# A change to a kernel

A Trainium2 kernel in raw Bass. Each change is traced through the code before it is run; then its result is given, and at the end why.

## The inputs

From the reference program:

~~~python
D_MODEL = 1024
BATCH = 1
SEQ = 512
DEPTH = 1
DEC_BATCH = 8
DEC_SEQ = 4
PAST_LEN = 4096
PAGE_SIZE = 128
H_RET = 4
DK_RET = D_MODEL // H_RET
DV_RET = 2 * DK_RET
D_RET_QK = H_RET * DK_RET
D_RET_V = H_RET * DV_RET
RET_CHUNK = 128
ROPE_BASE = 10000.0
GN_EPS = 1e-5
D_RNN = 1536
RNN_BLOCK = 128
N_RNN_BLOCKS = D_RNN // RNN_BLOCK
CONV_W = 4
LRU_C = 8.0
D_FF = -(-8 * D_MODEL // (3 * 256)) * 256
RMS_EPS = 1e-6
IN_WIDTHS = (D_RET_QK, D_RET_QK, D_RET_V, D_RET_V, D_RNN, D_RNN)
N_IN = sum(IN_WIDTHS)
SPLITS = tuple(int(s) for s in np.cumsum(IN_WIDTHS)[:-1])
kernel_name = "retnet_rglru_parallel_gated_decoder_step"
~~~

The reference program's inputs, by name, type and shape:

~~~text
x_prompt: float32 [1, 512, 1024]
x_sample: float32 [8, 4, 1024]
state_ret: float32 [1, 8, 4, 256, 512]
state_rnn_h: float32 [1, 8, 1536]
state_rnn_conv: float32 [1, 8, 3, 1536]
c_prompt: float32 [1, 1024]
c_sample: float32 [8, 1024]
w_ada: float32 [1, 1024, 6144]
b_ada: float32 [1, 6144]
norm_pre_mix: float32 [1, 1024]
norm_post_mix: float32 [1, 1024]
norm_pre_ffn: float32 [1, 1024]
norm_post_ffn: float32 [1, 1024]
w_in: float32 [1, 1024, 9216]
ret_gn_w: float32 [1, 2048]
w_br_ret: float32 [1, 2048, 1024]
conv_w: float32 [1, 4, 1536]
conv_b: float32 [1, 1536]
w_rg_a: float32 [1, 12, 128, 128]
b_rg_a: float32 [1, 1536]
w_rg_x: float32 [1, 12, 128, 128]
b_rg_x: float32 [1, 1536]
lru_param: float32 [1, 1536]
w_br_rnn: float32 [1, 1536, 1024]
w_mgate: float32 [1, 1024, 2048]
b_mgate: float32 [1, 2048]
w_out: float32 [1, 1024, 1024]
w_ffn_in: float32 [1, 1024, 5632]
w_ffn_out: float32 [1, 2816, 1024]
~~~

## The kernel

This version passes the check below. Parts that the changes do not touch are left out, as marked.

~~~python
from contextlib import ExitStack
import math
import numpy as np
import concourse.bass as bass
from concourse import mybir
ALU = mybir.AluOpType
ACT = mybir.ActivationFunctionType
F32 = mybir.dt.float32
F32R = mybir.dt.float32r
P = 128
D = 1024
KD = D // P
SEQ = 512
NB = 8
TS = 4
NS = NB * TS
T = SEQ + NS
HALF = T // 2
NSEQ = 1 + NB
PAST = 4096
H = 4
DK = 256
DV = 512
DR = 1536
NR = DR // P
# ... lines 26 to 29 left out
GN_EPS = 1e-5
RMS_EPS = 1e-6
# ... lines 32 to 43 stand in the diff
                  ("cross", H * NS)):
# ... lines 45 to 50 stand in the diff
ADA_EARLY = 3
RING = 3
AHEAD = 2
# ... lines 54 to 60 stand in the diff
    return float(np.float32(1.0) - np.float32(2.0) ** np.float32(-5.0 - h))
class Plan:
    def __init__(self):
        self.slabs = []
        self.slab = {}
# ... lines 66 to 73 left out
        self.bank = {}
# ... lines 75 to 79 left out
        self.slab[key] = len(self.slabs)
# ... lines 81 to 98 left out
        for side, key in enumerate(keys):
# ... lines 100 to 106 left out
        self.bank[key] = (b, self.uses[b])
# ... lines 108 to 111 left out
LAST_PARTS = (slice(0, 352), slice(352, T))
HELD = tuple(range(KD - RING, KD))
EARLY = 3
# ... lines 115 to 117 left out
FIRST = 4
PAIRS = NF - FIRST
PRODUCTS = 7
BLOCK = KD // 2 * P
def retention_units(h):
    after = {("v", 0): [], ("v", 1): ["tv0"], ("v", 2): ["tv1"], ("v", 3): ["tv2"], ("k", 0): ["tv3", "tvs"],
             ("q", 0): ["tk"]}
# ... lines 125 to 136 left out
    tiles = [("v", e) for e in range(ET)] + [("k", 0), ("k", 1), ("q", 0), ("q", 1)]
# ... lines 138 to 142 left out
def later_slabs(m, part):
    first = 4 * m + 2 * part
# ... lines 145 to 156 left out
    pl = Plan()
# ... lines 158 to 170 left out
        for half in range(2):
            bank(("mu", h, half))
    def var(h):
        for half in range(2):
# ... lines 175 to 220 left out
        after = retention_units(h)
# ... lines 222 to 248 left out
    for name, m, half in held:
        pl.step((name, m, "w", 0), (name, m, half))
    for key in (("post", 0), ("pre2", 0), ("post", 1), ("pre2", 1)):
        bank(key)
    for half in range(2):
# ... lines 254 to 260 left out
    pl.banks_before = list(pl.uses)
    for m in range(KD - 1):
        pl.whole(("fo", m), 3, FO_PARTS)
    last = ("fo", KD - 1)
# ... lines 265 to 270 left out
    for half in range(2):
# ... lines 272 to 293 left out
def hybrid_layer_kernel(nc, w, out):
    pl = make_plan()
    def val(table, key):
        at, n = table[key]
        return slice(at, at + n)
    with ExitStack() as top:
        def sem(name):
            return top.enter_context(nc.semaphore(name))
        def sb(ctx, name, shape, dt=F32):
            return ctx.enter_context(nc.sbuf_tensor(name, shape, dt))
        ps = top.enter_context(nc.psum_tensor("ps", [P, 8, 512], F32))
# ... lines 305 to 312 left out
        vec = sb(top, "vec", [P, NVEC])
        con = sb(top, "con", [P, NCON])
        mod = sb(top, "mod", [P, 48, NSEQ])
        scale2 = sb(top, "scale2", [P, KD, NSEQ])
        gate1 = sb(top, "gate1", [P, KD, NSEQ])
        gate2 = sb(top, "gate2", [P, KD, NSEQ])
        eps_rms = sb(top, "eps_rms", [P, 1])
# ... lines 320 to 390 left out
        norm = ExitStack()
        mo = sb(norm, "mo", [P, KD, T])
# ... lines 393 to 398 stand in the diff
        s13_raw = sb(ffn, "s13_raw", [P, 2, 2, BLOCK])
        a_tmp = sb(ffn, "a_tmp", [P, 2, T])
        early = ExitStack()
        sb(early, "first_a_hi", [P, EARLY * T])
        early_hi = sb(early, "early_hi", [P, 2 * EARLY, COLS], F32R)
        early_raw0 = sb(early, "early_raw0", [P, 4, COLS])
        sb(early, "first_a_lo", [P, (NF + EARLY) * T - EARLY * T - (2 * EARLY + 4) * COLS])
# ... lines 406 to 412 left out
        a22_raw = a_mem[:, 1, NF - 2, 0:BLOCK]
        x1_sq = early_raw0[:, 0:3, :].rearrange("p s c -> p (s c)")[:, 0:KD * HALF].rearrange("p (k t) -> p k t", k=KD)
# ... lines 415 to 421 stand in the diff
        raw_in = [sem(f"raw_in{i}") for i in range(RAW)]
        early_in = [sem(f"early_in{i}") for i in range(2 * EARLY)]
# ... lines 424 to 440 left out
                                                                        "norm_summed"))
        rs_ready, x_scaled = sem("rs_ready"), sem("x_scaled")
# ... lines 443 to 448 stand in the diff
        hist_ready, tails_saved = sem("hist_ready"), sem("tails_saved")
        xc_ready, u_ready, e_ready, su_ready = sem("xc_ready"), sem("u_ready"), sem("e_ready"), sem("su_ready")
# ... lines 451 to 464 left out
        y_normed, y_added = sem("y_normed"), sem("y_added")
# ... lines 466 to 473 left out
        def ccol(name, i=0, n=None, rows=P):
            a, k = CON[name]
            n = k if n is None else n
            return con[0:rows, a + i:a + i + n]
# ... lines 478 to 505 left out
        def block_columns(w, h, name, k):
            if name == "A22":
                at = HALF + k % 2 * P
                return h[:, k // 2, at:at + P]
            slab, side = {"A11": (0, 0), "A12": (0, 1), "S1": (1, 0), "S3": (1, 1), "S2": (2, 0), "S4": (2, 1)}[name]
            at = side * BLOCK + k * P
            return w[:, place_of(slab), at:at + P]
        def x_block(h, x, name):
            src, part, half = {"B11": (h, 0, 0), "B21": (h, 1, 0), "B22": (h, 1, 1), "XC": (x, 0, 0), "XB": (x, 0, 1),
# ... lines 515 to 518 left out
        def product_banks(p):
            if p % 2:
                return 4, 5, 6
            first, second = (2 * (pl.tile[(name, FIRST - 1)] % 2) for name in ("fg", "fu"))
            return first, first + 1, second
        def products_until(p, n):
            return PRODUCTS * p + n
        def a_count(n):
# ... lines 527 to 532 stand in the diff
            kind, n = pl.place[i]
            if kind == "early":
                return early_hi[:, n, :], early_lo[:, n, :], None
            r = pl.ringed.index(i)
# ... lines 537 to 545 left out
        def wait_full(eng, key):
            b, u = pl.bank[key]
            eng.wait_ge(bank_full[b], u + 1)
        def freed(key):
            b, u = pl.bank[key]
            return bank_free[b], u + 1
        def wait_freed(eng, key):
            eng.wait_ge(*freed(key))
# ... lines 554 to 559 left out
        def states_stored(eng):
            for i in range(STATES):
                eng.wait_ge(s_stored[i], 16 * len(range(i, H * NB, STATES)))
# ... lines 563 to 576 left out
        def scores(j):
            at = sum(SEQ - i * P for i in range(j))
# ... lines 579 to 584 left out
        class Own:
            def __init__(self, eng, step):
                self.eng, self.step, self.count = eng, step, {}
            def done(self, ins, signal=None, value=None, wait=True):
                signal = self.step if signal is None else signal
                ins.then_inc(signal, 1)
                if value is None:
                    value = self.count[id(signal)] = self.count.get(id(signal), 0) + 1
                if wait:
                    self.eng.wait_ge(signal, value)
        block = top.enter_context(nc.Block())
        @block.sync
        def _(sp):
# ... lines 598 to 609 left out
            def load_to(s):
                while nxt[0] <= s and nxt[0] < len(pl.slabs):
                    i = nxt[0]
                    key, cols = pl.slabs[i]
                    place, loaded, _, last = raw_slab(i)
                    if last is not None:
                        sp.wait_ge(lo_ready, last + 1)
                    sp.dma_start(place[:, 0:cols], slab_source(w, key)).then_inc(loaded, 16)
# ... lines 618 to 632 stand in the diff
            sp.dma_start(rg_w[:], w["w_rg"]).then_inc(rg_in, 16)
            def recurrences_done():
# ... lines 635 to 638 left out
            load_to(pl.slab[("bn", 1, "w", 0)])
# ... lines 640 to 656 left out
            sp.dma_start(xr_[:], w["x"]).then_inc(xres_in, 16)
            load_to(pl.slab[("fu", EARLY, "w", 0)])
            sp.wait_ge(x1_ready, 2 * KD)
            sp.dma_start(out["y"], xr_[:]).then_inc(x1_stored, 16)
# ... lines 661 to 686 left out
            cols = LAST_PARTS[1]
            sp.dma_start(xr_[:, :, cols], out["y"][:, :, cols]).then_inc(xres_in, 16)
            load_to(len(pl.slabs) - 1)
            for i, ks in enumerate(LAST_TILES):
                sp.wait_ge(y_done, i + 1)
                sp.dma_start(out["y"][:, ks, cols], xr_[:, ks, cols]).then_inc(stored, 16)
            sp.wait_ge(stored, 16 * (1 + len(LAST_TILES)))
        @block.tensor
        def _(pe):
# ... lines 696 to 699 left out
            def three_passes(dst, s, wcol, x_hi, x_lo, first, last):
                hi, lo, _ = parts_of(s)
# ... lines 702 to 707 left out
            def part_passes(dst, s, wcol, x_hi, x_lo, cols, first, last):
                hi, lo, _ = parts_of(s)
# ... lines 710 to 744 left out
            def modulation(bank, k, slab, last):
                for g in range(GROUPS):
                    mm = nc.tensor.matmul(ps[g * ROWS:(g + 1) * ROWS, bank, 0:ADA_COLS], c_rows[:, k, :],
                                          slab[:, g * ADA_COLS:(g + 1) * ADA_COLS], start=k == 0, stop=k == KD - 1,
                                          skip_group_check=True)
                mm.then_inc(last, 1)
            def ada_turn(rows, dst, signal):
                for j in range(ADA_COLS // P):
                    mm = nc.tensor.transpose(dst[:, j * P:(j + 1) * P], rows[:, j * P:(j + 1) * P], ccol("ident"))
                mm.then_inc(signal, 1)
            def add_squares(half, ks):
                if ks[0] == 0:
                    take_bank(("pre2", half))
# ... lines 758 to 771 stand in the diff
                for half in range(2):
                    mm = nc.tensor.matmul(ps[:, 6 + half, 0:HALF], ccol("ones"),
                                          sq_in[:, k, half * HALF:(half + 1) * HALF],
# ... lines 775 to 805 left out
            first_tiles("gr", range(KD // 2))
            for name in ("xr", "gr"):
                first_tiles(name, range(KD // 2, KD))
            def recurrent_gates(n):
                if n == 0:
                    pe.wait_ge(rg_in, 16)
                pe.wait_ge(xc_ready, n + 1)
                for g, name in enumerate(("r", "i")):
                    dst, full = take_pair((name, n))
# ... lines 815 to 817 left out
                    mm.then_inc(full, 1)
            def turn_later(b):
                pe.wait_ge(*pair_freed(("ad", b)))
                dst, full = take_pair(("adt", b))
# ... lines 822 to 856 left out
            def total(keys, src, ready, value):
                pe.wait_ge(ready, value)
                for half, key in enumerate(keys):
                    dst, full = take_bank(key)
                    nc.tensor.matmul(dst[:, 0:HALF], ccol("ones"), src[:, half * HALF:(half + 1) * HALF],
                                     start=True, stop=True).then_inc(full, 1)
# ... lines 863 to 866 left out
            def turn_v(h, e):
                wait_took(pe, ("v", h, e))
                dst, full = take_bank(("tv", h, e))
                for j in range(JT):
                    mm = nc.tensor.transpose(dst[:, j * P:(j + 1) * P], vf[:, e % 2, j * P:(j + 1) * P], ccol("ident"))
# ... lines 872 to 875 left out
                    mm = nc.tensor.transpose(dst[0:3 * NS, d * P:(d + 1) * P], src[:, d, :], ccol("ident"))
# ... lines 877 to 914 left out
            def final_state(h):
                for half in range(2):
                    wait_freed(pe, ("tk", h, half))
                for d in range(2):
                    dst, full = take_bank(("fs", h, d))
# ... lines 920 to 923 left out
            def cross(h, pair):
# ... lines 925 to 931 left out
                for b in (2 * pair, 2 * pair + 1):
                    u = h * NB + b
                    for d in range(2):
                        g = 2 * (b % 2) + d
                        nc.tensor.matmul(ps[g * NS:(g + 1) * NS, 7, :], q_st[:, d, NS * b:NS * (b + 1)],
                                         state[:, u % STATES, d, :], start=pair == 0, stop=pair == NB // 2 - 1 and g > 0,
                                         skip_group_check=True)
                if pair == NB // 2 - 1:
                    within_samples(h)
            def sample(h, b):
# ... lines 942 to 945 left out
                for d in range(2):
                    dst, full = take_bank(("sn", h, b, d))
# ... lines 948 to 950 left out
            def within_samples(h):
                wait_freed(pe, ("scs", h))
                wait_freed(pe, ("tvs", h))
                nc.tensor.matmul(ps[0:NS, 7, :], pms[:, :], v_raw[0:NS, :], start=False, stop=True,
                                 skip_group_check=True).then_inc(bank_full[7], 1)
            def turn_outputs(h):
                wait_freed(pe, ("os7", h))
                dst, full = take_bank(("os", h))
                for e in range(ET):
                    mm = nc.tensor.transpose(dst[:, e * P:(e + 1) * P], os_tok[:, e * P:(e + 1) * P], ccol("ident"))
                mm.then_inc(full, 1)
# ... lines 962 to 1009 left out
            def half_step(key, k):
                return part_passes(out_half(key), pl.slab[(key[0], key[1], "w", 0)], k * P, h_hi[:, k, :], h_lo[:, k, :],
                                   cols_of(key[2]), k == 0, k == KD - 1)
            for i, key in enumerate(held_halves()):
# ... lines 1014 to 1024 stand in the diff
                    for key in both:
                        claim_half(key)
                    for k in range(KD):
                        if (half, n, k) == (0, EARLY - 1, 0):
# ... lines 1029 to 1034 stand in the diff
                            mm = half_step(key, k)
                            if k == KD - 1:
                                mm.then_inc(multiplied, 1)
            for n in range(EARLY, FIRST):
                project(("fg", n), [KD], h_hi, h_lo)
                project(("fu", n), [KD], h_hi, h_lo)
            def product(bank, block, name, add=False):
# ... lines 1042 to 1082 left out
            last = ("fo", KD - 1)
            claim(last)
            for half in range(2):
                k = 0
                for i, n in enumerate(FO_PARTS):
                    s = pl.slab[(*last, "w", i)]
                    pe.wait_ge(lo_ready, s + 1)
                    for j in range(n):
                        mm = part_passes(out_part(half), s, j * P, a_hi[:, k, :], a_lo[:, k, :], LAST_PARTS[half], k == 0,
# ... lines 1092 to 1107 stand in the diff
            do = own.done
            nxt = [0]
            A = nc.scalar.activation
            def split_to(s):
                while nxt[0] <= s and nxt[0] < len(pl.slabs):
                    i = nxt[0]
                    cols = pl.slabs[i][1]
                    src, loaded, value, _ = raw_slab(i)
                    act.wait_ge(loaded, value)
                    hi, _, last = parts_of(i)
                    if last is not None:
                        act.wait_ge(multiplied, pl.slab_end[last])
                    if last_plain < i <= last_plain + RING:
                        act.wait_ge(product_done, products_until(PAIRS - 1, 4 + i - last_plain - 1))
                    A(hi[:, 0:cols], src[:, 0:cols], ACT.Copy).then_inc(hi_ready, 1)
# ... lines 1123 to 1128 left out
            def hi_of_first(part):
                act.wait_ge(samples_ready, part + 1)
                for k in range(part * KD // 2, (part + 1) * KD // 2):
                    if k % 2:
                        x = x_in[:, k, 0:SEQ]
                        do(A(x, x, ACT.Identity, scale=scale1[:, k, 0:1], bias=mod[:, k, 0:1]))
# ... lines 1135 to 1146 stand in the diff
                    do(A(sq_in[:, k, :], x_in[:, k, :], ACT.Square), sq_ready, wait=False)
            square_input(0)
            act.wait_ge(vec_in, 16)
            act.wait_ge(rows_clear, 1)
            do(A(csil, vec[:, val(VEC, "c")].rearrange("p (k c) -> p k c", k=KD), ACT.Sigmoid), sig_c, wait=False)
            do(A(tiny[:, 0, 0:NR], vec[:, val(VEC, "lru")], ACT.Abs))
            do(A(tiny[:, 1, 0:NR], tiny[:, 0, 0:NR], ACT.Exp, scale=-1.0), lru_e, wait=False)
# ... lines 1154 to 1159 left out
            for b in range(FIRST_BLOCKS):
                act.wait_ge(block_done, KD * (b + 1))
                do(A(ada_row0[:, b, :], ps[:, (2, 7)[b], 0:ADA_COLS], ACT.Copy), row_ready, wait=False)
# ... lines 1163 to 1178 left out
            def roots(tiles):
                for n in tiles:
                    do(A(ee[:, n % 2, :], rr[:, n % 2, :], ACT.Exp, scale=c2n[:, n:n + 1]), e_ready, wait=False)
                for n in tiles:
                    do(A(su[:, n % 2, :], uu[:, n % 2, :], ACT.Sqrt), su_ready, wait=False)
            def modulation_rows(b):
                act.wait_ge(late_used, KD * (b - FIRST_BLOCKS + 1))
                if b > FIRST_BLOCKS:
# ... lines 1187 to 1192 stand in the diff
                    act.wait_ge(xc_ready, n - 1)
                    act.wait_ge(tails_saved, n - 1)
# ... lines 1195 to 1198 left out
                do(A(halves(xc[:, n % 2, :]), t, ACT.Identity, scale=vcol("conv_w", 4 * n + 3), bias=vcol("conv_b", n)),
                   wait=False)
                do(A(xp[:, n % 2, 3:3 + HALF], t[:, 0, :], ACT.Copy), wait=False)
                do(A(xp[:, n % 2, 3 + HALF:3 + SEQ], t[:, 1, 0:SEQ - HALF], ACT.Copy), wait=False)
# ... lines 1203 to 1210 left out
                wait_tile(act, ("gr", n))
                do(A(halves(gelu[:, n % 3, :]), out_tile(("gr", n)), ACT.Gelu_apprx_tanh), *took(("gr", n)), wait=False)
# ... lines 1213 to 1229 left out
            def turned(key, dst, src, **kw):
                wait_full(act, key)
                do(A(dst, src, ACT.Copy, **kw), *freed(key), wait=False)
# ... lines 1233 to 1245 left out
            def unit(h, name):
# ... lines 1247 to 1253 left out
                elif name == "tk":
# ... lines 1255 to 1257 left out
                    for half in range(2):
                        wait_full(act, ("tk", h, half))
                        do(A(k_tok[:, 2 * half, :], spare(("tk", h, half))[:, 0:DK], ACT.Copy,
                             scale=ccol("kdec", 2 * half * H + h, 1)), wait=False)
                        turned(("tk", h, half), k_tok[:, 2 * half + 1, :], spare(("tk", h, half))[:, DK:2 * DK],
                               scale=ccol("kdec", (2 * half + 1) * H + h, 1))
# ... lines 1264 to 1314 left out
            def gated(name, m, gate, added):
# ... lines 1316 to 1319 left out
                do(A(halves(sqn[:, m % 2, :]), t, ACT.Square), sq_ready, wait=False)
                do(A(mo[:, m, 0:HALF], t[:, 0, :], ACT.Copy, scale=gate[:, m, 0:1]), wait=False)
                do(A(mo[:, m, HALF:SEQ], t[:, 1, 0:SEQ - HALF], ACT.Copy, scale=gate[:, m, 0:1]), wait=False)
                do(A(mo[:, m, SEQ:T], t[:, 1, SEQ - HALF:HALF], ACT.Copy), *took((name, m)), wait=False)
            def gated_half(name, m, half, t, gate, added, read):
                wait_tile(act, (name, m, half))
                act.wait_ge(sq_added, added)
                do(A(sqn[:, m % 2, cols_of(half)], t, ACT.Square), sq_ready, wait=False)
                if half == 0:
                    do(A(mo[:, m, 0:HALF], t, ACT.Copy, scale=gate[:, m, 0:1]), *read, wait=False)
                    return
                do(A(mo[:, m, HALF:SEQ], t[:, 0:SEQ - HALF], ACT.Copy, scale=gate[:, m, 0:1]), wait=False)
                do(A(mo[:, m, SEQ:T], t[:, SEQ - HALF:HALF], ACT.Copy), *read, wait=False)
# ... lines 1333 to 1339 left out
            def square_of_sum(half, k):
                act.wait_ge(x1_ready, KD * half + k + 1)
                do(A(x1_sq[:, k, :], xr_[:, k, cols_of(half)], ACT.Square), xsq_ready, wait=False)
            def hi_of_second(half, k):
                act.wait_ge(h_scaled, KD * half + k + 1)
                do(A(h_hi[:, k, prompt_of(half)], mo[:, k, prompt_of(half)], ACT.Identity, bias=mod[:, 3 * KD + k, 0:1]),
                   h_hi_ready, wait=False)
            def keep(half):
                at = prompt_of(half)
                for k in range(KD):
                    act.wait_ge(h_ready, KD * (1 + half) + k + 1)
                    do(A(mo[:, k, at], mo[:, k, at], ACT.Identity, bias=mod[:, 3 * KD + k, 0:1]), h_kept, wait=False)
            def silu_half(n, half):
                wait_tile(act, ("fg", n, half))
                if n >= 2:
                    act.wait_ge(a_ready, EARLY * half + n - 1)
                do(A(a_tmp[:, n % 2, cols_of(half)], out_half(("fg", n, half)), ACT.Silu), half_gated, wait=False)
            act.wait_ge(mix_ready, KD)
            states_stored(act)
            for m in range(KD - len(HELD)):
                split_to(pl.slab[("wo", m + 2, "w", 0)])
                gated("wo", m, gate1, max(m - 2, 1) if m >= 2 else 0)
# ... lines 1362 to 1376 stand in the diff
            keep(0)
# ... lines 1378 to 1384 stand in the diff
            def plain_ahead(key):
                split_to(min(pl.slab[(*key, "w", 0)] + AHEAD, last_plain))
            def hi_of_sum(i):
                act.wait_ge(x_summed, i + 1)
                name = ("XC", "XB", "XA", "XD")[i]
                do(A(x_block(None, x_hi, name), x_block(None, mo, name), ACT.Copy), x_hi_ready, wait=False)
# ... lines 1391 to 1400 left out
            def hi_of_blocks(p, slab):
# ... lines 1402 to 1416 left out
                elif slab < 3:
                    act.wait_ge(multiplied, pl.slab_end[pl.ringed[pl.ringed.index(last_plain) + 1 + slab - RING]])
# ... lines 1419 to 1421 left out
            def copy_part(p, i, product):
# ... lines 1423 to 1425 left out
                q, _, t = product_banks(p)
                do(A(copied(i), ps[:, t if i == 1 else q, 0:HALF], ACT.Copy), part_copied, wait=False)
# ... lines 1428 to 1433 left out
            for n in range(EARLY, FIRST):
                plain_ahead(("fg", n))
                act.wait_ge(a_ready, EARLY + n - 1 if n >= EARLY + 2 else n + 2)
# ... lines 1437 to 1458 left out
            for m in range(KD - 1):
                ahead(("fo", m), 2)
                gated("fo", m, gate2, KD + max(m - 2, 1) if m >= 2 else 0)
                if m == 0:
                    do(A(sqn[:, 1, 0:1], eps_rms[:, 0:1], ACT.Sqrt), wait=False)
            ahead(("fo", KD - 1), 2)
            last = KD - 1
            for part, cols in enumerate(LAST_PARTS):
                t, end = out_part(part), min(cols.stop, SEQ)
                wait_tile(act, ("fo", last, part))
                act.wait_ge(sq_added, KD + KD - 3)
                do(A(sqn[:, last % 2, cols], t, ACT.Square), sq_ready, wait=False)
                do(A(mo[:, last, cols.start:end], t[:, 0:end - cols.start], ACT.Copy, scale=gate2[:, last, 0:1]),
                   *((None, None) if part else (mo_ready, 2)), wait=False)
# ... lines 1473 to 1479 stand in the diff
            do = own.done
            V = nc.vector
            nxt = [0]
            def split_to(s):
                while nxt[0] <= s and nxt[0] < len(pl.slabs):
                    i = nxt[0]
                    cols = pl.slabs[i][1]
                    dve.wait_ge(hi_ready, i + 1)
                    hi, lo, _ = parts_of(i)
# ... lines 1489 to 1496 left out
            def all_samples(x):
                return x[:, :, SEQ:T].rearrange("p k (b t) -> p k b t", t=TS)
            def for_samples(vals):
                return vals[:, :, 1:NSEQ].unsqueeze(3).to_broadcast([P, KD, NB, TS])
            def lo_of_input(first, x, k):
                dve.wait_ge(h_hi_ready, first + k + 1)
# ... lines 1503 to 1518 left out
            def add_bias(tile, src, g, n):
                per = ADA_COLS // P
                bias = vcol("b_ada", tile, per * n).rearrange("p (g j) -> p g j", j=per)
# ... lines 1522 to 1528 left out
            def first_input(part):
                ks = slice(part * KD // 2, (part + 1) * KD // 2)
                dve.wait_ge(turned0, part + 1)
# ... lines 1532 to 1557 left out
                    do(V.scalar_tensor_tensor(c, p[:, j:j + SEQ], vcol("conv_w", 4 * n + j), c, ALU.mult, ALU.add),
                       wait=False)
                    do(V.scalar_tensor_tensor(cs, s[:, :, j:j + TS], vcol("conv_w", 4 * n + j), cs, ALU.mult, ALU.add),
                       xc_ready if j == 2 else None)
# ... lines 1562 to 1576 left out
                do(V.tensor_tensor(h0a[:], first_a, vcol("h0", NB * n, NB), ALU.mult))
# ... lines 1578 to 1614 left out
            do(V.tensor_tensor(gate1[:], mod[:, 2 * KD:3 * KD, :], channels("n_post"), ALU.mult))
            do(V.scalar_tensor_tensor(scale2[:], mod[:, 4 * KD:5 * KD, :], 1.0, channels("n_pre2"), ALU.add, ALU.mult))
            do(V.tensor_tensor(gate2[:], mod[:, 5 * KD:6 * KD, :], channels("n_post2"), ALU.mult))
# ... lines 1618 to 1665 left out
                    do(V.scalar_tensor_tensor(x, x, vcol("gn", ET * h + e), rs_gn, ALU.mult, ALU.mult))
# ... lines 1667 to 1772 left out
            def add_to_norm(ready, m, cols, signal):
                dve.wait_ge(sq_ready, KD + ready)
                a = sqn[:, 0, cols] if m == 1 else rsn[:, cols]
                do(V.tensor_tensor(rsn[:, cols], a, sqn[:, m % 2, cols], ALU.add), signal)
            whole = slice(0, T)
            items = [(m, whole) for m in range(KD - len(HELD))] + [(m, cols_of(half)) for half in range(2) for m in HELD]
# ... lines 1779 to 1803 stand in the diff
                        dve.wait_ge(h_hi_ready, KD * (1 + half) + k)
                        do(V.scalar_tensor_tensor(h_lo[:, k - 1, at], mo[:, k - 1, at], mod[:, 3 * KD + k - 1, 0:1],
                                                  h_hi[:, k - 1, at].bitcast(F32), ALU.add, ALU.subtract), h_ready)
            def product_half(n, half):
                key = ("fu", n, half)
                t = a_tmp[:, n % 2, cols_of(half)]
                dve.wait_ge(half_gated, EARLY * half + n + 1)
# ... lines 1811 to 1813 left out
            for m, cols in items[0:KD - len(HELD)]:
                split_to(pl.slab[("wo", m + 2, "w", 0)])
                if m:
                    add_to_norm(m + 1, m, cols, sq_added)
            split_to(pl.slab[("wo", KD - 1, "w", 0)])
            for m in HELD:
                add_held(0, m)
            split_to(pl.slab[("fu", EARLY - 1, "w", 0)])
# ... lines 1822 to 1837 stand in the diff
                    product_half(0, 0)
            hs2 = mo[:, :, SEQ:T]
# ... lines 1840 to 1847 stand in the diff
            second_input(1, samples_of_second)
            product_half(2, 0)
# ... lines 1850 to 1879 left out
            gate, up = a_tmp[:, 0, :], a_tmp[:, 1, :]
            def first_row(p, half):
                _, s, t = product_banks(p)
# ... lines 1883 to 1889 left out
            def gated_pair(p):
                dve.wait_ge(half_gated, 2 * EARLY + p + 1)
# ... lines 1892 to 1944 left out
            first = len(items)
            for m in range(KD - 1):
                ahead(("fo", m), 2)
                if m:
                    add_to_norm(first + m + 1, m, whole, sq_added)
# ... lines 1950 to 1975 stand in the diff
        def _(pool):
            own = Own(pool, pool_step)
# ... lines 1978 to 1987 left out
            do(G.tensor_scalar(t, vec[:, val(VEC, "lru")], -1.0, 0.0, ALU.mult, ALU.max))
            do(G.tensor_scalar(s, s, 2.0, 0.0, ALU.mult, ALU.add))
            do(G.tensor_tensor(s, s, t, ALU.add))
# ... lines 1991 to 1996 stand in the diff
                pool.wait_ge(u_ready, n + 1)
                do(G.tensor_tensor(ii[:, n % 2, :], ii[:, n % 2, :], xc[:, n % 2, :], ALU.mult), ix_ready, wait=False)
            def last(n):
# ... lines 2000 to 2005 left out
                do(G.tensor_copy(xs[:, n % 2, :, 0:3], vcol("conv_in", NB * 3 * n, NB * 3).rearrange(
                    "p (b j) -> p b j", j=3)), hist_ready)
# ... lines 2008 to 2031 left out
            for h in range(H):
                for e in range(ET):
# ... lines 2034 to 2036 left out
                    do(G.tensor_copy(v3[:, e, :].rearrange("p (r c) -> p r c", r=3),
                                     vf[:, e % 2, SEQ:T].unsqueeze(1).to_broadcast([P, 3, NS])), v3_ready, wait=False)
# ... lines 2039 to 2041 left out
                do(G.tensor_copy(k3[:].rearrange("p d (r c) -> p d r c", r=3),
                                 k_r[:, :, SEQ:T].unsqueeze(2).to_broadcast([P, 2, 3, NS])), k3_ready, wait=False)
                wait_freed(pool, ("tks", h))
                for b in range(NB):
# ... lines 2046 to 2055 left out
                    if STATES <= u + 2 < H * NB:
                        last = u + 2 - STATES
                        pool.wait_ge(s_stored[last % STATES], 16 * (last // STATES + 1))
# ... lines 2059 to 2072 left out
            for k in range(0, KD, 2):
                pool.wait_ge(y_normed, k + 2)
# ... lines 2075 to 2077 left out
def constants():
    con = np.zeros((P, NCON), np.float32)
    def put(name, rows, a):
        at, n = CON[name]
        con[0:rows, at:at + n] = np.asarray(a, np.float64).reshape(rows, n)
    lg = [math.log(gamma(h)) for h in range(H)]
    put("ident", P, np.eye(P))
    put("ones", P, np.ones((P, P)))
    p = np.arange(P)
    ks = DK ** -0.5
    put("kdec", P, [[[ks * math.exp(lg[h] * (SEQ - 1 - j * P - i)) for h in range(H)] for j in range(JT)] for i in p])
    row = np.arange(3 * NS) % NS
    put("kmask", 3 * NS, [[[ks * math.exp(lg[h] * (TS - 1 - r % TS)) * (r // TS == b) for b in range(NB)]
                           for h in range(H)] for r in row])
    put("sdec", NS, [[[ks * math.exp(lg[h] * (i - j)) * (i // TS == j // TS and i >= j) for i in range(NS)]
                      for h in range(H)] for j in range(NS)])
    put("cross", P, [[[math.exp(lg[h] * (i % TS + 1)) for i in range(NS)] for h in range(H)] for _ in p])
# ... lines 2095 to 2102 left out
    kk, mm = w.shape
    return w.reshape(kk // P, P, mm // P, P).transpose(2, 1, 0, 3).reshape(mm // P, P, kk)
def kernel(**inputs):
# ... lines 2106 to 2108 left out
    at = {}
# ... lines 2110 to 2130 left out
    q, k, v, g, xr, gr = (weight_tiles(win[:, a:b]) for a, b in zip(cuts[:-1], cuts[1:]))
# ... lines 2132 to 2148 left out
    arrays, ins, dst = {}, {}, {}
# ... lines 2150 to 2153 left out
    for name, shape in outs.items():
        dst[name] = nc.dram_tensor(f"out_{name}", shape, F32, kind="ExternalOutput").ap()
# ... lines 2156 to 2159 left out
    last = rnn[:, :, 0:9].transpose(2, 1, 0).reshape(NSEQ, DR)
# ... lines 2161 to 2164 left out
~~~

## The check

Each version is built for the chip and then run in the instruction-level simulator with its race detector on. The run must end, and the outputs must be finite and agree with the reference within bounds. A version can fail by a data race, a semaphore race, a deadlock, NaN or inf, wrong values, a read of memory that it has not written, or a refusal by the build. The simulator fills memory that was never written with NaN and refuses most reads of bytes that still belong to an earlier tile.

## Change 1, to the kernel above

~~~diff
--- before.py
+++ after.py
@@ -32,12 +32,14 @@
 GELU_C = 2.0 * math.sqrt(2.0 / math.pi)
 VEC = {}
 _at = 0
-for _name, _n in (("b_ada", 48), ("n_pre", 8), ("n_post", 8), ("n_pre2", 8), ("n_post2", 8), ("gn", 16),
-                  ("conv_w", NR * 4), ("conv_b", NR), ("b_a", NR), ("b_x", NR), ("lru", NR), ("b_ga", 8),
-                  ("b_gb", 8), ("h0", NR * NB), ("conv_in", NR * NB * 3), ("c", KD * NSEQ)):
+for _name, _n in (("b_ada", 48), ("n_pre", 8), ("lru", NR), ("c", KD * NSEQ), ("n_post", 8), ("n_pre2", 8),
+                  ("n_post2", 8), ("gn", 16), ("conv_w", NR * 4), ("conv_b", NR), ("b_a", NR), ("b_x", NR), ("b_ga", 8),
+                  ("b_gb", 8), ("h0", NR * NB), ("conv_in", NR * NB * 3)):
     VEC[_name] = (_at, _n)
     _at += _n
 NVEC = _at
+FIRST_VEC = VEC["n_post"][0]
+GROUPS = 4
 CON = {}
 _at = 0
 for _name, _n in (("ident", P), ("ones", P), ("kdec", JT * H), ("kmask", H * NB), ("sdec", H * NS),
@@ -45,6 +47,7 @@
     CON[_name] = (_at, _n)
     _at += _n
 NCON = _at
+FIRST_CON = CON["kdec"][0]
 RAW = 2
 STATES = 4
 ADA_RING = 13
@@ -54,7 +57,6 @@
 COLS = 1024
 ADA_BLOCKS = 6
 FIRST_BLOCKS = 2
-GROUPS = 4
 ADA_COLS = COLS // GROUPS
 ROWS = 32
 def gamma(h):
@@ -393,6 +395,7 @@
         xr_ = sb(norm, "x_res", [P, KD, T])
         sqn = sb(norm, "sqn", [P, 2, T])
         rsn = sb(norm, "rsn", [P, T])
+        roots_of = sb(norm, "roots_of", [P, 2, (LAST_PARTS[0].stop - LAST_PARTS[0].start) // GROUPS])
         norm.close()
         x_lo = sb(ffn, "x_lo", [P, KD, T], F32R)
         x_hi = sb(ffn, "x_hi", [P, KD, T], F32R)
@@ -415,7 +418,7 @@
         a_hi = sb(ffn, "a_hi", [P, NF, T], F32R)
         a_lo = sb(ffn, "a_lo", [P, NF, T], F32R)
         ffn.close()
-        vec_in, con_in, rg_in = sem("vec_in"), sem("con_in"), sem("rg_in")
+        vec_in, con_in, rest_in, rg_in = sem("vec_in"), sem("con_in"), sem("rest_in"), sem("rg_in")
         x_loaded = [sem(f"x_loaded{i}") for i in range(4)]
         ada_in = [sem(f"ada_in{i}") for i in range(FIRST_BLOCKS * KD)]
         late_in = ada_in[0:ADA_RING]
@@ -443,6 +446,7 @@
         samples_ready = sem("samples_ready")
         mo_ready, half_gated = sem("mo_ready"), sem("half_gated")
         xsq_ready, h_scaled = sem("xsq_ready"), sem("h_scaled")
+        inverted, spread = sem("inverted"), sem("spread")
         modulated, h_hi_ready, h_ready = sem("modulated"), sem("h_hi_ready"), sem("h_ready")
         sig_c, lru_e = sem("sig_c"), sem("lru_e")
         eps_ready, z_ready, c4_ready = sem("eps_ready"), sem("z_ready"), sem("c4_ready")
@@ -527,6 +531,17 @@
             return 2 * EARLY + max(n - EARLY + 1, 0)
         def cols_of(half):
             return slice(half * HALF, (half + 1) * HALF)
+        NORMS = {("post", 0): cols_of(0), ("pre2", 0): cols_of(0), ("post", 1): cols_of(1), ("pre2", 1): cols_of(1),
+                 ("post2", 0): LAST_PARTS[0], ("post2", 1): LAST_PARTS[1]}
+        def number(key):
+            return list(NORMS).index(key)
+        def quarter(key):
+            return (NORMS[key].stop - NORMS[key].start) // GROUPS
+        def quarter_roots(key):
+            return roots_of[:, number(key) % 2, 0:quarter(key)]
+        def one_over_of(key, cols):
+            at = NORMS[key].start
+            return ps[:, 7, cols.start - at:cols.stop - at]
         def prompt_of(half):
             return slice(half * HALF, HALF if half == 0 else SEQ)
         def parts_of(i):
@@ -618,15 +633,18 @@
                     nxt[0] += 1
             def load_x(i):
                 sp.dma_start(x_in[:, 2 * i:2 * i + 2, :], w["x"][:, 2 * i:2 * i + 2, :]).then_inc(x_loaded[i], 16)
-            sp.dma_start(con[:], w["con"]).then_inc(con_in, 16)
+            sp.dma_start(con[:, 0:FIRST_CON], w["con"][:, 0:FIRST_CON]).then_inc(con_in, 16)
             load_x(0)
-            sp.dma_start(vec[:], w["vec"]).then_inc(vec_in, 16)
+            sp.dma_start(vec[:, 0:FIRST_VEC], w["vec"][:, 0:FIRST_VEC]).then_inc(vec_in, 16)
             for i in range(1, 4):
                 load_x(i)
             for n in range(FIRST_BLOCKS * KD):
                 if n == KD:
                     load_to(pl.slab[("xr", 0, "w", 0)])
                 sp.dma_start(ada_raw[:, n, :], w["w_ada"][n // KD, n % KD]).then_inc(ada_in[n], 16)
+            load_to(pl.slab[("gr", 0, "w", 0)])
+            sp.dma_start(vec[:, FIRST_VEC:], w["vec"][:, FIRST_VEC:]).then_inc(rest_in, 16)
+            sp.dma_start(con[:, FIRST_CON:], w["con"][:, FIRST_CON:]).then_inc(rest_in, 16)
             load_to(pl.slab[("gr", 1, "w", 0)])
             sp.wait_ge(h_ready, KD)
             sp.wait_ge(c4_ready, 1)
@@ -758,14 +776,25 @@
                 dst, full = ps[:, pl.bank[("pre2", half)][0], :], bank_full[pl.bank[("pre2", half)][0]]
                 for k in ks:
                     pe.wait_ge(xsq_ready, KD * half + k + 1)
-                    mm = nc.tensor.matmul(dst[:, 0:HALF], ccol("ones"), x1_sq[:, k, :], start=k == 0, stop=k == KD - 1)
+                    mm = quarter_sums(dst, x1_sq[:, k, :], HALF // GROUPS, k == 0, k == KD - 1)
                 if k == KD - 1:
                     mm.then_inc(full, 1)
-            def total_part(key, cols, value):
+            def quarter_sums(dst, x, n, first, last):
+                for g in range(GROUPS):
+                    mm = nc.tensor.matmul(dst[g * ROWS:(g + 1) * ROWS, 0:n], ccol("ones", 0, ROWS), x[:, g * n:(g + 1) * n],
+                                          start=first, stop=last, skip_group_check=True)
+                return mm
+            def total_part(key, value):
                 pe.wait_ge(norm_summed, value)
                 dst, full = take_bank(key)
-                nc.tensor.matmul(dst[:, 0:cols.stop - cols.start], ccol("ones"), rsn[:, cols], start=True,
-                                 stop=True).then_inc(full, 1)
+                quarter_sums(dst, rsn[:, NORMS[key]], quarter(key), True, True).then_inc(full, 1)
+            def spread_factors(key):
+                pe.wait_ge(inverted, number(key) + 1)
+                n = quarter(key)
+                for g in range(GROUPS):
+                    mm = nc.tensor.matmul(ps[:, 7, g * n:(g + 1) * n], ccol("ident", g * ROWS, 1).to_broadcast([P, P]),
+                                          quarter_roots(key), start=True, stop=True, skip_group_check=True)
+                mm.then_inc(spread, 1)
             pe.wait_ge(con_in, 16)
             for k in range(KD):
                 pe.wait_ge(sq_ready, k + 1)
@@ -1014,11 +1043,14 @@
                 claim_half(key)
                 for k in range(KD):
                     if i == len(HELD) and k == KD // 2:
-                        total_part(("post", 0), cols_of(0), 1)
+                        total_part(("post", 0), 1)
+                    if i == len(HELD) and k == KD - 1:
+                        spread_factors(("post", 0))
                     mm = half_step(key, k)
                 mm.then_inc(multiplied, 1)
             add_squares(0, range(KD))
-            total_part(("post", 1), cols_of(1), 2)
+            total_part(("post", 1), 2)
+            spread_factors(("pre2", 0))
             for half in range(2):
                 for n in range(EARLY):
                     both = [(name, n, half) for name in ("fg", "fu")]
@@ -1029,6 +1061,10 @@
                             add_squares(1, range(0, KD - 2))
                         if (half, n, k) == (0, EARLY - 1, 3):
                             add_squares(1, range(KD - 2, KD))
+                        if (half, n, k) == (0, 1, 1):
+                            spread_factors(("post", 1))
+                        if (half, n, k) == (0, EARLY - 1, 5):
+                            spread_factors(("pre2", 1))
                         if n == 0:
                             pe.wait_ge(h_ready, KD * (1 + half) + k + 1)
                         for key in both:
@@ -1092,16 +1128,18 @@
                                          k == NF - 1)
                         k += 1
                         if half and (i, j) == (0, 3):
-                            total_part(("post2", 0), LAST_PARTS[0], 3)
+                            total_part(("post2", 0), 3)
+                        if half and (i, j) == (0, 7):
+                            spread_factors(("post2", 0))
                     if half or i == len(FO_PARTS) - 1:
                         mm.then_inc(multiplied, 1)
             cols = LAST_PARTS[1]
             dst, full = take_bank(("post2", 1))
-            dst = dst[:, 0:cols.stop - cols.start]
             pe.wait_ge(sq_added, 2 * KD - 2)
-            nc.tensor.matmul(dst, ccol("ones"), rsn[:, cols], start=True, stop=False)
+            quarter_sums(dst, rsn[:, cols], quarter(("post2", 1)), True, False)
             pe.wait_ge(sq_ready, SQUARES)
-            nc.tensor.matmul(dst, ccol("ones"), sqn[:, (KD - 1) % 2, cols], start=False, stop=True).then_inc(full, 1)
+            quarter_sums(dst, sqn[:, (KD - 1) % 2, cols], quarter(("post2", 1)), False, True).then_inc(full, 1)
+            spread_factors(("post2", 1))
         @block.scalar
         def _(act):
             own = Own(act, act_step)
@@ -1135,12 +1173,16 @@
                     else:
                         act.wait_ge(modulated, k // 2 + 1)
                     do(A(h_hi[:, k, :], x_in[:, k, :], ACT.Copy), h_hi_ready, wait=False)
-            def std(key, half, dst, n, eps, cols=None):
+            def std(key, half, dst, n, eps):
                 wait_full(act, (*key, half))
                 b = pl.bank[(*key, half)][0]
-                cols = cols_of(half) if cols is None else cols
+                cols = cols_of(half)
                 do(A(dst[:, cols], ps[:, b, 0:cols.stop - cols.start], ACT.Sqrt, bias=eps[:, 0:1], scale=1.0 / n),
                    *freed((*key, half)), wait=False)
+            def roots_of_part(key):
+                wait_full(act, key)
+                do(A(quarter_roots(key), ps[:, pl.bank[key][0], 0:quarter(key)], ACT.Sqrt, bias=eps_rms[:, 0:1],
+                     scale=1.0 / D), *freed(key), wait=False)
             def square_input(i):
                 act.wait_ge(x_loaded[i], 16)
                 for k in (2 * i, 2 * i + 1):
@@ -1187,6 +1229,7 @@
                     wait_pair(act, ("adt", b - 1))
                 do(A(ada_row[:, :], ps[:, 4, 0:ADA_COLS], ACT.Copy), *pair_freed(("ad", b)), wait=False)
             act.wait_ge(h_ready, KD)
+            act.wait_ge(rest_in, 32)
             for n in range(NR):
                 ahead(("xr", n))
                 if n >= 2:
@@ -1362,15 +1405,15 @@
             split_to(pl.slab[("wo", KD - 1, "w", 0)])
             for m in HELD:
                 held_tile(m, 0)
-            std(("post",), 0, rsn, D, eps_rms)
+            roots_of_part(("post", 0))
             split_to(pl.slab[("fu", EARLY - 1, "w", 0)])
             x1 = iter(range(KD))
             for m, n in zip(HELD, (2, 3, 3)):
                 held_tile(m, 1)
                 for _ in range(n):
                     square_of_sum(0, next(x1))
-            std(("pre2",), 0, rsn, D, eps_rms)
-            std(("post",), 1, rsn, D, eps_rms)
+            roots_of_part(("pre2", 0))
+            roots_of_part(("post", 1))
             for k in range(KD):
                 hi_of_second(0, k)
             silu_half(0, 0)
@@ -1378,7 +1421,7 @@
             for k in range(KD):
                 square_of_sum(1, k)
             silu_half(1, 0)
-            std(("pre2",), 1, rsn, D, eps_rms)
+            roots_of_part(("pre2", 1))
             for k in range(KD):
                 hi_of_second(1, k)
             silu_half(2, 0)
@@ -1473,7 +1516,7 @@
                 if part:
                     do(A(mo[:, last, SEQ:T], t[:, SEQ - cols.start:T - cols.start], ACT.Copy), *took(("fo", last)),
                        wait=False)
-                std(("post2",), part, rsn, D, eps_rms, cols)
+                roots_of_part(("post2", part))
         @block.vector
         def _(dve):
             own = Own(dve, dve_step)
@@ -1779,25 +1822,29 @@
             def add_held(half, m):
                 i = items.index((m, cols_of(half)))
                 add_to_norm(i + 1, m, cols_of(half), norm_summed if m == KD - 1 else sq_added)
-            def one_over(key, half):
-                wait_freed(dve, (key, half))
-                r = rsn[:, cols_of(half)]
-                do(V.reciprocal(r, r))
+            def one_over(*key):
+                wait_freed(dve, key)
+                r = quarter_roots(key)
+                do(V.reciprocal(r, r), inverted)
+            def wait_spread(*key):
+                dve.wait_ge(spread, number(key) + 1)
             def add_normed(half, k, signal):
-                y, x, r = (t[:, prompt_of(half)] for t in (mo[:, k, :], xr_[:, k, :], rsn))
-                do(V.tensor_tensor(y, y, r, ALU.mult))
+                y, x = (t[:, prompt_of(half)] for t in (mo[:, k, :], xr_[:, k, :]))
+                do(V.tensor_tensor(y, y, one_over_of(("post", half), prompt_of(half)), ALU.mult))
                 do(V.tensor_tensor(x, x, y, ALU.add), signal, wait=False)
-            def samples_normed(gate):
+            def over_samples(key):
+                return one_over_of(key, slice(SEQ, T)).unsqueeze(1).to_broadcast([P, KD, NS])
+            def samples_normed():
                 y, x = mo[:, :, SEQ:T], xr_[:, :, SEQ:T]
-                do(V.tensor_tensor(all_samples(mo), all_samples(mo), for_samples(gate), ALU.mult))
-                do(V.tensor_tensor(y, y, rsn[:, SEQ:T].unsqueeze(1).to_broadcast([P, KD, NS]), ALU.mult))
+                do(V.tensor_tensor(y, y, over_samples(("post", 1)), ALU.mult))
                 do(V.tensor_tensor(x, x, y, ALU.add))
             def second_input(half, between=None):
                 at = prompt_of(half)
                 for k in range(KD + 1):
                     if k < KD:
-                        do(V.scalar_tensor_tensor(mo[:, k, at], xr_[:, k, at], scale2[:, k, 0:1], rsn[:, at], ALU.mult,
-                                                  ALU.mult), h_scaled, wait=False)
+                        do(V.scalar_tensor_tensor(mo[:, k, at], xr_[:, k, at], scale2[:, k, 0:1],
+                                                  one_over_of(("pre2", half), at), ALU.mult, ALU.mult), h_scaled,
+                           wait=False)
                     if between is not None and k == 1:
                         between()
                     if k:
@@ -1822,16 +1869,20 @@
             dve.wait_ge(xres_in, 16)
             dve.wait_ge(mo_ready, 1)
             one_over("post", 0)
+            wait_spread("post", 0)
             x1 = iter(range(KD))
             for m, n in zip(HELD, (4, 2, 2)):
                 for _ in range(n):
                     add_normed(0, next(x1), x1_ready)
                 add_held(1, m)
             one_over("pre2", 0)
+            wait_spread("pre2", 0)
             second_input(0)
             one_over("post", 1)
             wait_took(dve, pl.half_tile[("wo", KD - 1, 1)][0])
-            samples_normed(gate1)
+            do(V.tensor_tensor(all_samples(mo), all_samples(mo), for_samples(gate1), ALU.mult))
+            wait_spread("post", 1)
+            samples_normed()
             for k in range(KD):
                 add_normed(1, k, x1_ready)
                 if k == KD // 2:
@@ -1840,8 +1891,9 @@
             do(V.tensor_tensor(all_samples(mo), all_samples(xr_), for_samples(scale2), ALU.mult))
             product_half(1, 0)
             one_over("pre2", 1)
+            wait_spread("pre2", 1)
             def samples_of_second():
-                do(V.tensor_tensor(hs2, hs2, rsn[:, SEQ:T].unsqueeze(1).to_broadcast([P, KD, NS]), ALU.mult))
+                do(V.tensor_tensor(hs2, hs2, over_samples(("pre2", 1)), ALU.mult))
                 do(V.tensor_tensor(all_samples(mo), all_samples(mo), for_samples(mod[:, 3 * KD:4 * KD, :]), ALU.add))
                 do(V.tensor_copy(h_hi[:, :, SEQ:T], hs2))
                 do(V.tensor_tensor(h_lo[:, :, SEQ:T], hs2, h_hi[:, :, SEQ:T].bitcast(F32), ALU.subtract))
@@ -1950,26 +2002,24 @@
             ahead(("fo", KD - 1), 2)
             def norm_first(k):
                 y = mo[:, k, LAST_PARTS[0]]
-                do(V.tensor_tensor(y, y, rsn[:, LAST_PARTS[0]], ALU.mult), y_normed, wait=False)
+                do(V.tensor_tensor(y, y, one_over_of(("post2", 0), LAST_PARTS[0]), ALU.mult), y_normed, wait=False)
             def add_last(ks):
                 at = LAST_PARTS[1]
                 y, x = mo[:, ks, at], xr_[:, ks, at]
-                r = rsn[:, at].unsqueeze(1).to_broadcast([P, ks.stop - ks.start, at.stop - at.start])
+                r = one_over_of(("post2", 1), at).unsqueeze(1).to_broadcast([P, ks.stop - ks.start, at.stop - at.start])
                 do(V.tensor_tensor(y, y, r, ALU.mult))
                 do(V.tensor_tensor(x, x, y, ALU.add), y_done, wait=False)
-            def one_over_last(part):
-                wait_freed(dve, ("post2", part))
-                r = rsn[:, LAST_PARTS[part]]
-                do(V.reciprocal(r, r))
             add_to_norm(first + KD, KD - 1, LAST_PARTS[0], norm_summed)
             dve.wait_ge(mo_ready, 2)
-            one_over_last(0)
+            one_over("post2", 0)
+            wait_spread("post2", 0)
             for k in range(KD):
                 norm_first(k)
             wait_took(dve, ("fo", KD - 1))
             do(V.tensor_tensor(all_samples(mo), all_samples(mo), for_samples(gate2), ALU.mult))
             dve.wait_ge(xres_in, 32)
-            one_over_last(1)
+            one_over("post2", 1)
+            wait_spread("post2", 1)
             for ks in LAST_TILES:
                 add_last(ks)
         @block.gpsimd
@@ -1991,6 +2041,7 @@
             do(G.tensor_scalar(c2n[:], s, -8.0, 0.0, ALU.mult, ALU.add))
             do(G.tensor_scalar(c4[:], s, 4.0, 0.0, ALU.mult, ALU.add), c4_ready)
             pool.wait_ge(h_ready, KD)
+            pool.wait_ge(rest_in, 32)
             for i in range(2):
                 do(G.memset(xp[:, i, 0:3], 0.0))
             def inputs(n):
~~~

### Trace

1. The hunks in order.
- `VEC` reordered so b_ada, n_pre, lru, c lead; `FIRST_VEC` and `GROUPS` defined there.
- `FIRST_CON` = start of kdec (ident and ones precede it).
- `roots_of` [P, 2, 88] added at the end of the `norm` stack.
- Semaphores `rest_in`, `inverted`, `spread`.
- Helpers `NORMS`, `number`, `quarter`, `quarter_roots`, `one_over_of` (PSUM bank 7).
- SP: `vec` and `con` loaded in two parts.
- PE: `quarter_sums`, `spread_factors`, and their call sites for post, pre2, post2.
- ACT: `roots_of_part` replaces `std` on `rsn`; `rest_in` wait.
- DVE: `one_over` on quarters, `wait_spread`, factors read from bank 7.
- Pool: `rest_in` wait.

2. Split loads. Both rest DMAs increment `rest_in`, and both readers wait for 32, so an intermediate count cannot satisfy the wait. Before that point the printed readers use `b_ada` (DVE, in `add_bias`), `c` (ACT, after `vec_in`), `lru` (ACT and Pool), and ident and ones; all are in the first parts. ACT waits `rest_in` before the loop that uses conv_w and conv_b; Pool waits before conv_in. DVE has no printed `rest_in` wait but reads conv_w, h0, n_post. Its convolution accumulates into `xc`, first written by ACT's `A(halves(xc...), bias=vcol("conv_b", n))`, which follows ACT's wait. The printed h0 product and the gate1/scale2/gate2 lines stand after that on DVE. The exact DVE wait is left out, but the convolution cannot be ordered without one on ACT.

3. Could SP block before the rest DMAs? `load_to(pl.slab[("gr", 0, "w", 0)])` was already implied by `load_to` of gr 1. Any `lo_ready` wait in it needs early splits, and ACT and Pool wait `rest_in` only after `h_ready` ≥ 8. The slab order is partly left out; the first two slabs fit RAW = 2. No cycle appears.

4. Shapes. HALF = 272, quarter 68; LAST_PARTS give 352/4 = 88 and 192/4 = 48. `roots_of` holds 88. Widest spread: 4·88 = 352 fp32, within one bank of 512. `one_over_of(("post",1), prompt_of(1))` is columns 0:240 and samples are 240:272; post2 part 1 is 0:192.

5. Mathematics. `quarter_sums` puts the partition sum of quarter g on rows 32g..32g+31. Each g is its own quadrant, so start on k = 0 clears only that bank × quadrant, as the Trainium skill's PSUM page states; the four accumulation chains stay independent. ACT takes the root of all 128 rows and DVE inverts them. The spread uses column 32g of the identity broadcast to 128 columns: out[m, n] = roots[32g, n]. That is the right quarter, and all 128 rows of the moving operand are written, so zero times unwritten NaN does not arise. Four starts in bank 7 cover disjoint columns; a start clears bits, not data, so earlier quarters survive.

6. Legality. Each DVE operation reads one tensor from PSUM (`one_over_of`) beside SBUF operands. Matmul outputs start at 0/32/64/96, as `modulation` already does. Pool is not given bank 7. The stationary step of 0 stays within a partition; no printed rule forbids it.

7. Slot reuse in `roots_of`: number % 2 gives 0,1,0,1,0,1. ACT writes slot 0 for post 1 after `wait_full`, which follows PE's `total_part(("post", 1), 2)`, issued after `spread_factors(("post", 0))`. Matmuls finish in program order per the skill's TensorE page, so the old read is over. pre2 1 follows spread pre2 0; post2 0 follows spread post 1; post2 1 follows spread pre2 1. All closed.

8. Bank 7 reuse: does a spread overwrite factors still being read?
- post 0: `add_normed`'s multiply is waited on before `one_over("pre2", 0)` raises `inverted` to 2.
- pre2 0: `second_input` issues `h_scaled` operations with wait=False, but the last `h_lo` step waits `h_hi_ready`, which ACT raises only after `h_scaled`. Then `inverted` becomes 3.
- post 1: waited multiplies, then 4. pre2 1: as pre2 0, and 5 is far later.
- post2 0: `norm_first` uses wait=False on `y_normed`. The next DVE operations are the gate2 multiply and the reciprocal that raises `inverted` to 6. Is `norm_first(7)` surely finished? VectorE is strict FIFO, and its next op starts after the pipe empties. The code also relies on this for one engine: `gated` writes `mo` with three copies and only the last signals `took`. Closed.

9. Bank 7 against other owners. Products use 4, 5, 6 or tile banks `2 * (tile % 2)` and the next, so 0 to 3. Retention uses bank 7 through `within_samples`, and `turn_outputs` makes PE wait for os7 to be freed before wo. Whether `bank(("post", 0))` and its companions can return 7 lies in left-out lines; no printed line shows it.

10. Deadlock, post 0. On held half i = 3, PE totals at k = 4 and spreads at k = 7, waiting `inverted` ≥ 1. DVE needs `norm_summed` 1 earlier (half-0 tiles, i = 0..2), `xres_in`, `mo_ready` 1, and ACT's root. ACT runs `roots_of_part(("post", 0))` after its half-0 tiles, then `split_to` of the early slabs, which DVE's split needs; early places return `last` None, so no `multiplied` wait arises. SP's conditions for the `xr_` load are left out. No need for half 3 is printed.

11. pre2 0 and post 1. PE: add_squares(0), total post 1, spread pre2 0. DVE finishes `add_held(1, m)` before `one_over("pre2", 0)`, so `norm_summed` 2 arrives. Spread post 1 at (0, 1, 1) needs `inverted` 3, after `second_input(0)`, which needs only ACT. `product_half(0, 0)` comes after that spread on DVE; claims for n = 1 need two more half banks, and with four banks 0–3 n = 0 takes two, so product 0 is not required. Then `add_squares(1, ...)` at n = 2 waits squares that ACT makes after `add_normed(1)`. No cycle.

12. pre2 1 and post2. Spread at (0, 2, 5) follows the sums at k = 3; DVE's `product_half(1, 0)` needs n = 1 only. Spread post2 0 at (0, 7) requires FO_PARTS[0] ≥ 8; 22 blocks in three slabs of at most 1024/128 = 8 force some part to be 8, and an 8,7,7 or 8,8,6 split reaches j = 7. The constant is left out. The last spread comes after both sums.

13. Overlay. mo and xr_ take 34816 bytes, as x_lo and x_hi do; sqn and rsn reach 41344 and `roots_of` ends at 42048. `s13_raw` covers 34816 to 43008, so it already covered that stretch and nothing in ffn moves. The roots' last early read (spread pre2 1) precedes `second_input(1)`'s `h_scaled`, the stage where `rsn` was formerly last read. post2 roots come after the products. `rsn` now keeps sums, but `add_to_norm` with m == 1 restarts from `sqn`.

14. Weighing. No printed line yields a fault. The riskiest access is PE's rewrite of bank 7 for post2 1 after `norm_first`, closed by `one_over("post2", 1)` raising `inverted` behind those reads on an in-order engine. Residual doubt sits with the bank assignment in step 9 and the constant in step 12. The forecast is a pass.

Verdict before the run: it passes the check (chance of passing: 77 in 100).

### Result

The version passed the check.

## Why change 1 passed

A near version failed with a data race:

~~~text
PsumBankConflict: PSUM bank conflict (core 0): PE WRITE(ps) and the earlier PE WRITE(ps) both use PSUM bank 7, partitions 0-31, and nothing orders them: the earlier instruction is PE instruction #6594 and engine PE is only synchronized with PE instructions through #6584. PSUM collision: two Tensor Engine matmuls from different row tiles (stationary operands at SBUF partitions 0 and 32, tiling mode 32x128) write the same PSUM bank quadrant (partitions 0-127 and 0-127) without ordering. The PE array runs different row tiles of one tiling mode concurrently; on trn2 this is NRT error 1004 (PSUM_COLLISION) at 4 or more fp32 columns per matmul and silently wrong sums at 1-2 columns.
[cut]
~~~

From that version to this one:

~~~diff
--- before.py
+++ after.py
@@ -44,5 +44,5 @@
 _at = 0
 for _name, _n in (("ident", P), ("ones", P), ("kdec", JT * H), ("kmask", H * NB), ("sdec", H * NS),
-                  ("cross", H * NS), ("pick", P)):
+                  ("cross", H * NS)):
     CON[_name] = (_at, _n)
     _at += _n
@@ -791,9 +791,8 @@
             def spread_factors(key):
                 pe.wait_ge(inverted, number(key) + 1)
-                n, pick = quarter(key), ccol("pick")
+                n = quarter(key)
                 for g in range(GROUPS):
-                    mm = nc.tensor.matmul(ps[:, 7, g * n:(g + 1) * n], pick[g * ROWS:(g + 1) * ROWS, :],
-                                          quarter_roots(key)[g * ROWS:(g + 1) * ROWS, :], start=True, stop=True,
-                                          skip_group_check=True)
+                    mm = nc.tensor.matmul(ps[:, 7, g * n:(g + 1) * n], ccol("ident", g * ROWS, 1).to_broadcast([P, P]),
+                                          quarter_roots(key), start=True, stop=True, skip_group_check=True)
                 mm.then_inc(spread, 1)
             pe.wait_ge(con_in, 16)
@@ -2136,5 +2135,4 @@
     put("ident", P, np.eye(P))
     put("ones", P, np.ones((P, P)))
-    put("pick", P, [[k % ROWS == 0 for _ in range(P)] for k in range(P)])
     p = np.arange(P)
     ks = DK ** -0.5
~~~

The change could most easily have broken in `spread_factors`: four matmuls write disjoint columns of bank 7 on all 128 partitions, with no wait between them. The line that keeps this right is the operand pair `ccol("ident", g * ROWS, 1).to_broadcast([P, P])` with `quarter_roots(key)`. Both operands cover all 128 partitions, so every matmul uses the whole array. Column 32g of the identity selects row 32g of the roots, so the result is the same for all 128 output partitions.

The near version sliced both operands to `g * ROWS:(g + 1) * ROWS`. That put the matmuls in different row tiles. The message names stationary operands at SBUF partitions 0 and 32, tiling mode 32x128, both writing bank 7; the pair is likely g = 0 and g = 1 of one call. Disjoint columns do not help, because a collision is judged by bank and quadrant.

The rule comes from the message, and the Trainium skill's PSUM page agrees: different row tiles may not write one bank at the same time, and software must order them. `quarter_sums` is safe on this point: it contracts over all 128 partitions and its four outputs sit in different quadrants, that is, in different column tiles.

The pass is a simulator result and settles nothing about the chip.

The trace in hindsight. Steps 5 and 6 come nearest to deciding the case: step 5 notes that all 128 rows of the moving operand are written, but only to exclude NaN. Neither asks whether the four writes to bank 7 come from different row tiles, so the main risk was closed without being seen.

Step 8 is false in "its next op starts after the pipe empties": the skill's VectorE page says that a next op that is not held starts earlier. The line it cites for support, in `gated`, is ScalarE code.

Step 2 (DVE's order after `rest_in`), step 9 (bank assignment), step 11 (half banks) and step 12 (`FO_PARTS`) rested on left-out lines. The pass settles those doubts for the simulator; a first part under 8 would never have issued `spread_factors(("post2", 0))`.

To carry over. When a change puts several matmuls with different stationary operands into one PSUM bank, check which SBUF partitions each operand spans: slices at different 32-partition starts are different row tiles, and disjoint output columns do not keep them from colliding.
